# A change to a kernel

A Trainium2 kernel in raw Bass. Each change is traced through the code before it is run; then its result is given, and at the end why.

## The inputs

From the reference program:

~~~python
D_MODEL = 1024
BATCH = 1
SEQ = 512
DEPTH = 2
MIX_WIDTH = 2 * D_MODEL
RET_WIDTH = MIX_WIDTH // 4
SSD_WIDTH = MIX_WIDTH // 2
FOX_WIDTH = MIX_WIDTH // 4
RET_HEAD_DIM = 128
RET_HEADS = RET_WIDTH // RET_HEAD_DIM
SSD_HEAD_DIM = 64
SSD_HEADS = SSD_WIDTH // SSD_HEAD_DIM
SSD_GROUPS = 2
SSD_STATE = 128
CONV_K = 4
CONV_DIM = SSD_WIDTH + 2 * SSD_GROUPS * SSD_STATE
FOX_HEAD_DIM = 64
FOX_HEADS = FOX_WIDTH // FOX_HEAD_DIM
CHUNK = 128
Q_BLOCK = 128
ROPE_BASE = 10000.0
EPS = 1e-6
IN_SIZES = (RET_WIDTH, RET_WIDTH, RET_WIDTH, RET_WIDTH,
            CONV_DIM, SSD_HEADS, SSD_WIDTH,
            FOX_WIDTH, FOX_WIDTH, FOX_WIDTH, FOX_WIDTH,
            FOX_HEADS)
N_IN = sum(IN_SIZES)
IN_OFFSETS = tuple(int(v) for v in np.cumsum(IN_SIZES)[:-1])
HEAD_DIM = 64
N_A_LAYERS = DEPTH // 2
N_B_LAYERS = DEPTH - N_A_LAYERS
MEM_LEN = 256
MEM_HEADS = 4
MEM_W = MEM_HEADS * HEAD_DIM
RWKV_HEADS = (D_MODEL - MEM_W) // HEAD_DIM
RWKV_W = RWKV_HEADS * HEAD_DIM
def setup_inputs(seed=0):
    out = dict(first_inputs(seed))
    for name, value in second_inputs(seed + 1).items():
        if name != "x":
            out[name + "_2"] = value
    return out
def setup_inputs(seed=0):
    import zlib
    import numpy as np
    out = dict(_drawn_inputs(seed))
    spreads = {}
    factors = {'norm_g': 4.22,
     'conv_b': 5.12,
     'ssd_norm_g': 6.94,
     'b_forget': 2.754,
     'ffn_pre_norm_2': 4.432,
     'mix_norm_2': 3.249,
     'ffn_post_norm_2': 5.507,
     'mem_norm_2': 8.0,
     'mem_q_norm_2': 8.0,
     'mem_k_norm_2': 8.0,
     'a_w_up_2': 4.86,
     'a_a0_2': 3.374,
     'a_kk_scale_2': 56.28,
     'a_k_a_2': 5.947,
     'a_lnx_g_2': 36.013,
     'a_lnx_b_2': 64.0,
     'b_q_norm_2': 8.0,
     'kv_norm_2': 8.0,
     'kv_k_norm_2': 8.0,
     'rel_bias_2': 13.362}
    for name, (base, spread) in spreads.items():
        noise = np.random.default_rng([zlib.crc32(name.encode()), seed]).standard_normal(out[name].shape)
        drawn = base * np.exp(spread * noise) if base else spread * noise
        out[name] = __import__('jax').numpy.asarray(drawn.astype(out[name].dtype))
    for name, factor in factors.items():
        out[name] = (out[name] * factor).astype(out[name].dtype)
    return out
~~~

## The kernel

This version passes the check below. Parts that the changes do not touch are left out, as marked.

~~~python
from contextlib import ExitStack, contextmanager
import numpy as np
import concourse.bass as bass
from concourse import mybir
F32 = mybir.dt.float32
F32R = mybir.dt.float32r
U32 = mybir.dt.uint32
I32 = mybir.dt.int32
ALU = mybir.AluOpType
ACT = mybir.ActivationFunctionType
AX_X = mybir.AxisListType.X
P = 128
T = 512
NT = T // P
D = 1024
KD = D // P
DEPTH = 2
# ... lines 18 to 22 left out
SSD_HEADS, SSD_DIM = 16, 64
SSD_GROUPS = 2
FOX_HEADS, FOX_DIM = 8, 64
# ... lines 26 to 29 left out
DTF_F = 32
NDTF = 64
# ... lines 32 to 39 left out
MEM = 256
# ... lines 41 to 43 left out
DIL_HEADS = 4
# ... lines 45 to 49 left out
TWO_PI = 2 * np.pi
C1 = 6.28125
# ... lines 52 to 57 stand in the diff
FOX_TILES = 16
def vec_columns():
    at, out = 0, {}
# ... lines 61 to 91 left out
    pick = (row % NDTF == np.arange(NDTF)).astype(float)
# ... lines 93 to 116 left out
    at, where, arrays = 0, {}, []
# ... lines 118 to 146 left out
class Signal:
    def __init__(self, handle, total=0):
        self.handle, self.total, self.base = handle, total, total
    def inc(self, k=1):
        self.total += k
        return self.handle, k
    def ge(self, n):
        return self.handle, self.base + n
    def so_far(self):
        return self.handle, self.total
class Share:
    def __init__(self, signal, n):
        self.handle, self.start = signal.handle, signal.total
        signal.total += n
    def inc(self, k=1):
        return self.handle, k
    def ge(self, n):
# ... lines 164 to 169 stand in the diff
def weave(programs):
    heads = [[next(p, None), n, p] for n, p in enumerate(programs)]
    while True:
        left = [h for h in heads if h[0] is not None]
# ... lines 174 to 178 left out
    def sp(self, sp):
        return ()
# ... lines 181 to 188 left out
class Core:
    def __init__(self, nc, ctx, dram):
        self.nc, self.dram, self.ctx = nc, dram, ctx
# ... lines 192 to 201 left out
        self.aux = [ctx.enter_context(nc.psum_tensor(f"aux{s}", [P, T], F32)) for s in range(4)]
# ... lines 203 to 213 left out
        self.at = at
# ... lines 215 to 217 left out
    def place(self, name, shape, kb, dtype=F32):
        return self.nc.alloc_sbuf_tensor_at(name, shape, dtype, offset=self.at + int(kb * 1024))
    def sb(self, name, shape, dtype=F32, ctx=None):
        return (ctx or self.ctx).enter_context(self.nc.sbuf_tensor(name, shape, dtype))
    def sig(self, name):
        if name not in self.signals:
            if self.spare:
                handle, total = self.spare.pop()
            else:
                handle, total = self.ctx.enter_context(self.nc.semaphore(name)), 0
# ... lines 228 to 233 left out
    def share(self, name, n):
        return Share(self.sig(name), n)
    def c(self, name, rows=P):
        at, n = CONST[name]
        return self.const[0:rows, at:at + n]
    def r(self, name):
        at, n = CONST[name]
        return self.rounded[:, at:at + n]
    def v(self, name, j=0, rows=P):
        at, _ = VEC[name]
        return self.vec[0:rows, at + j:at + j + 1]
    def vs(self, name):
        at, n = VEC[name]
# ... lines 247 to 279 left out
    def occupy(self, pe, bank, n=1):
# ... lines 281 to 284 left out
        tensor, at, k = self.stream[g]
# ... lines 286 to 298 left out
NORM_AT, NORM_LATE = 4.2, 10.0
X_AT, S_AT = -64, -48
class Segment:
    def __init__(self, count, moving, reader, n=T, ready=None, after=None, pause=0.0, late=0.0,
                 banks=None, step=None, release=None):
        self.count, self.moving, self.reader = count, moving, reader
        self.n, self.ready, self.after, self.pause, self.late = n, ready, after, pause, late
        self.banks, self.step, self.release = banks, step, release
class Linear(Stage):
    def __init__(self, core, segments, at=0.0):
        self.core, self.tiles, self.taken, self.starts, self.banks = core, [], [], [], []
# ... lines 310 to 326 left out
        core.piece = g
    def freed_count(self, engine):
        done = self.core.freed[engine]
# ... lines 330 to 404 left out
        self.core, self.tiles_before = core, tiles_before
# ... lines 406 to 414 left out
    def __init__(self, body, free=None):
        self.body, self.free_there = body, free
# ... lines 417 to 425 left out
    def __init__(self, dst, rstd, ready, made=None):
        self.dst, self.rstd, self.ready, self.made = dst, rstd, ready, made
# ... lines 428 to 435 left out
    def __init__(self, scale, then=None, after=None, factor=None):
        self.scale, self.then, self.after, self.factor = scale, then, after, factor
# ... lines 438 to 442 left out
        core, x = self.core, self.core.x
# ... lines 444 to 469 left out
    def __init__(self, core, gains, pairs, square_gains=(None,), squares=None):
        self.core, self.gains, self.pairs, self.square_gains = core, gains, pairs, square_gains
        self.squares = squares or [core.squares[:, 6 + i, :] for i in range(2)]
# ... lines 473 to 477 left out
        core, x = self.core, self.core.x
# ... lines 479 to 486 left out
        core, x = self.core, self.core.x
# ... lines 488 to 494 left out
        core = self.core
# ... lines 496 to 510 left out
    def __init__(self, core, at, summed, dst, bank=None, in_bank=False):
        self.core, self.start, self.summed, self.dst = core, at, summed, dst
        self.bank = bank or core.aux[0]
        self.src = core.ss[0]
        self.in_bank = in_bank
        self.total = core.share("rstd_total", 0 if in_bank else 1)
        self.rooted, self.inverted, self.spread, self.made = (
            core.share("rstd_" + s, 1) for s in ("root", "inverse", "spread", "made"))
    def pe(self, pe):
        core, bank = self.core, self.bank
        def sums():
            yield self.start
            pe.wait_ge(*self.summed)
            for t in range(NT):
                mm = pe.matmul(bank[:, t:t + 1], self.src[:, t * P:(t + 1) * P], core.c("ones")[:, 0:1], start=True,
                               stop=True)
            mm.then_inc(*self.total.inc())
        def spreads():
            yield self.start + 2.6
            pe.wait_ge(*self.inverted.ge(1))
            for t in range(NT):
                mm = pe.matmul(bank[:, t * P:(t + 1) * P], column(core.norm_small[:, t:t + 1]), core.c("ident"),
                               start=True, stop=True)
            mm.then_inc(*self.spread.inc())
        return (spreads(),) if self.in_bank else (sums(), spreads())
    def act(self, act):
        core = self.core
# ... lines 538 to 544 left out
        core = self.core
# ... lines 546 to 556 left out
    def __init__(self, core, at, summed, apply_at):
        self.core, self.start, self.summed, self.apply_at = core, at, summed, apply_at
        self.total, self.rooted, self.step, self.spread, self.made, self.applied = (
            core.share("rstd_" + s, n) for s, n in (("total", 1), ("root", 2), ("step", 5), ("spread", 2), ("made", 2),
                                                    ("applied", KD)))
    def pe(self, pe):
        core = self.core
# ... lines 564 to 582 left out
        core = self.core
        small = core.norm_small
# ... lines 585 to 612 left out
        core = self.core
        small = core.norm_small
# ... lines 615 to 628 left out
    def __init__(self, ffn, first, h):
        self.ffn, self.first_pair, self.h = ffn, first, h
# ... lines 631 to 663 left out
    def __init__(self, core, op, ready, rstd, rstd_ready, then=None, last=None, after=None, late=NORM_LATE):
# ... lines 665 to 669 left out
        for kind, c in FF_ORDER:
# ... lines 671 to 682 left out
def column(ap, n=P):
    return bass.AP(ap.tensor, ap.offset, [list(ap.ap[0]), [0, n]])
class Startup(Stage):
    def __init__(self, core):
        self.core = core
# ... lines 688 to 691 left out
        self.step, self.rows = core.share("angle_step", 16), core.share("ones_row_made", 1)
# ... lines 693 to 778 left out
            def step(ins):
                nonlocal n
                n += 1
                ins.then_inc(*self.step.inc())
                dve.wait_ge(*self.step.ge(n))
# ... lines 784 to 820 left out
    def __init__(self, core, jobs, rows, slots, sums, cond, at, pace, issuer, apart=0.0):
        self.apart = apart
        self.core, self.jobs, self.slots, self.sums, self.cond = core, jobs, slots, sums, cond
# ... lines 824 to 828 left out
        self.landed = [core.share(f"ada_landed{i}", 16 * len(range(i, chunks, m))) for i in range(m)]
# ... lines 830 to 833 left out
        l, kind = self.jobs[job]
# ... lines 835 to 849 left out
    def sp(self, sp):
        return (self.loads(("sp", sp)),)
# ... lines 852 to 912 left out
class NormIn(Stage):
    def __init__(self, core, l, rstd_ready, mod_ready, at=0.0, shift_late=0.0):
        self.core, self.l, self.start, self.shift_late = core, l, at, shift_late
        self.rstd_ready, (self.scale_ready, self.shift_ready) = rstd_ready, mod_ready
        self.src, self.hi, self.lo = (core.share("norm_" + s, KD) for s in ("src", "hi", "lo"))
    def dve(self, dve):
        core = self.core
# ... lines 920 to 928 left out
        def lows():
            for j in range(KD):
                yield self.start + self.shift_late + 1.4 * j + 0.5
                dve.wait_ge(*self.hi.ge(j + 1))
                dve.scalar_tensor_tensor(out=core.op[1][:, j, :], in0=core.squares[:, j, :],
                                         scalar=core.mod[:, self.l, j:j + 1],
                                         in1=core.op[0][:, j, :].bitcast(F32), op0=ALU.add,
                                         op1=ALU.subtract).then_inc(*self.lo.inc())
        return scaled(), lows()
    def act(self, act):
        def highs():
            core = self.core
            for j in range(KD):
# ... lines 942 to 945 left out
                act.activation(core.op[0][:, j, :], core.squares[:, j, :], ACT.Identity,
                               bias=core.mod[:, self.l, j:j + 1]).then_inc(*self.hi.inc())
# ... lines 948 to 952 left out
def at(buf, j, lo=0, hi=T):
    return buf[:, j, lo:hi]
class Convolution(Reader):
    def __init__(self, core, l, xbc, sums):
        self.core, self.l, self.xbc, self.sums = core, l, xbc, sums
        self.summed, self.done, self.tap = (core.share("conv_" + s, n) for s, n in (
            ("summed", NXBC), ("done", NXBC), ("tap", 2 * NXBC)))
# ... lines 960 to 963 left out
    def act(self, act, u, bank, end, done):
# ... lines 965 to 970 left out
        act.activation(self.sums[:, u % 2, :], bank, ACT.Identity, scale=self.weight(3, j),
                       bias=self.core.v(f"conv_b{self.l}", j)).then_inc(self.core.freed["act"].handle, 1)
# ... lines 973 to 976 left out
    def dve(self, dve, u, bank, end, done):
        j = self.tile(u)
        yield end + 2.4
        sums = self.sums[:, u % 2, :]
        dve.wait_ge(*self.free(u))
        for k in (2, 1, 0):
            if k < 2:
                dve.wait_ge(*self.tap.ge(2 * u + 2 - k))
            ins = dve.scalar_tensor_tensor(out=sums, in0=self.xbc[:, j, k:k + T], scalar=self.weight(k, j),
# ... lines 986 to 992 stand in the diff
        self.xbc = core.place("ssd_in", [P, NXBC, CONV_K - 1 + T], 0)
        self.out = self.xbc[:, :, CONV_K - 1:CONV_K - 1 + T]
# ... lines 995 to 1001 stand in the diff
        self.sums = core.place("conv_sums", [P, 2, T], X_AT + 8)
        self.xdt = core.squares[:, :, :].rearrange("p (b k) t -> p b (k t)", b=NT)
        self.cum = mixed[0:NDTF, 0:4, :]
        self.conv = Convolution(core, l, self.xbc, self.sums)
        self.units = [(pair, b) for pair in range(SSD_HEADS // 2) for b in range(NT)]
        n = len(self.units)
# ... lines 1008 to 1018 stand in the diff
        core, mixed, banks = self.core, self.mixed, self.core.acc[0:2]
# ... lines 1020 to 1024 left out
        self.t0, self.tx, self.tm, self.pace = (linear.starts[first], linear.starts[first + 1],
                                                linear.starts[first + 3], pace)
        self.first_tile = linear.freed_of(first)
    class SoftIn(Reader):
        def __init__(self, ssd):
            self.ssd = ssd
        def act(self, act, u, bank, end, done):
# ... lines 1032 to 1037 left out
            act.activation(s.w[0], bank[0:NDTF, :], ACT.Identity, scale=s.core.c("sign", NDTF),
                           bias=s.tiny[0:NDTF, 0:1]).then_inc(s.core.freed["act"].handle, 1)
    def act(self, act):
        core, (z, e, lw, d), tiny = self.core, self.w, self.tiny
        def soft():
# ... lines 1043 to 1046 left out
            yield self.t0 + 9.0
            act.wait_ge(*self.z_made.ge(1))
            act.activation(e, e, ACT.Exp, scale=-1.0).then_inc(*self.exped.inc())
# ... lines 1050 to 1069 stand in the diff
                yield self.pair_time(pair) + 3.0
                act.wait_ge(*self.gated.ge(pair + 1))
# ... lines 1072 to 1074 left out
    def visit(self, u, lag=0.0):
        return self.tm + 2 * self.pace * (u // 2) + (u % 2) * lag
    def pair_time(self, pair):
        return self.visit(NT * pair + NT) + 0.6
    def dve(self, dve):
        core, (z, e, lw, d), tiny = self.core, self.w, self.tiny
        def soft():
            n = 0
            def step(ins):
                nonlocal n
                n += 1
                ins.then_inc(*self.step.inc())
                dve.wait_ge(*self.step.ge(n))
# ... lines 1088 to 1091 left out
            yield self.t0 + 8.0
            dve.wait_ge(*self.first_tile)
            dve.scalar_tensor_tensor(out=e, in0=z, scalar=-1.0, in1=z, op0=ALU.mult,
                                     op1=ALU.max).then_inc(*self.z_made.inc())
# ... lines 1096 to 1102 stand in the diff
            dve.tensor_scalar(d, lw, -1.0, None, ALU.add).then_inc(*self.dt_ready.inc())
            yield self.t0 + 16.0
            dve.wait_ge(*self.exped.ge(2))
# ... lines 1106 to 1115 left out
            for b, at in enumerate((32.4, 38.0, 43.6, 43.6)):
                yield self.t0 + at
                dve.tensor_tensor_scan(self.cum[0:SSD_HEADS, b, b * P:T], ones16[:, b * P:T],
                                       d[0:SSD_HEADS, b * P:T], 0.0, ALU.mult, ALU.add
                                       ).then_inc(*self.cum_made.inc())
            yield self.t0 + 49.2
            dve.tensor_tensor_scan(self.cum[DTF_F:DTF_F + FOX_HEADS, 0, :],
# ... lines 1123 to 1140 stand in the diff
                if k == 9:
                    dve.wait_ge(*self.kept.ge(2))
                bank, at = core.aux[k % 4], self.CB_AT
                if k < 9:
                    g, b = divmod(k - 1, NT)
                    dve.tensor_copy(self.cb[g][:, at[b]:at[b] + T - b * P], bank[:, 0:T - b * P]
                                    ).then_inc(*self.kept.inc())
                else:
                    g, b = divmod(k - 9, NT)
                    dve.tensor_tensor(
                        self.xdt[:, b, g * T:(g + 1) * T].rearrange("p (h d) -> p h d", d=SSD_DIM),
                        bank[:, :].rearrange("p (h d) -> p h d", d=SSD_DIM),
                        rep(self.dt_tok[:, b, 8 * g:8 * g + 8], SSD_DIM), ALU.mult).then_inc(*self.kept.inc())
        def heads():
            cb, at = self.cb, self.CB_AT
            for u, (pair, b) in enumerate(self.units):
                n = T - b * P
                yield self.visit(u, 2.4) + 3.0
# ... lines 1159 to 1165 stand in the diff
            out, mixed = self.out, self.mixed
            for pair in range(8):
# ... lines 1168 to 1172 left out
                dve.wait_ge(*self.skipped.ge(pair + 1))
# ... lines 1174 to 1179 stand in the diff
            for pair in range(8):
# ... lines 1181 to 1186 left out
                else:
# ... lines 1188 to 1194 stand in the diff
        return max(self.t0 + 76.0 + 7.2 * ((k - 9) // NT), self.tx + 5.6 * (8 + 4 * ((k - 9) // NT)) + 10.0) + 1.8 * ((k - 9) % NT)
    def pe(self, pe):
        core, (z, e, lw, d) = self.core, self.w
        def prepare():
# ... lines 1199 to 1202 left out
            pe.wait_ge(*self.cum_made.ge(NT + 1))
# ... lines 1204 to 1208 left out
            for k in range(1, self.PREP):
# ... lines 1210 to 1219 left out
                else:
# ... lines 1221 to 1223 left out
                    for j in range(4):
# ... lines 1225 to 1245 stand in the diff
                if b == 0 and pair < len(self.banks_free):
                    pe.wait_ge(*self.banks_free[pair])
                if b == 0 and pair >= 2:
                    pe.wait_ge(*self.skipped.ge(pair - 1))
                pe.wait_ge(*self.weighted.ge(u + 1))
# ... lines 1251 to 1260 stand in the diff
        n = len(srcs)
        self.hi, self.lo = core.share("split_tile_hi", n), core.share("split_tile_lo", n)
# ... lines 1263 to 1271 left out
    def dve(self, dve):
        def lows():
            for j, src in enumerate(self.srcs):
# ... lines 1275 to 1277 left out
                if self.gain:
                    ins = dve.scalar_tensor_tensor(out=self.pair[1][:, j, :], in0=src, scalar=self.gain(j),
                                                   in1=hi, op0=ALU.mult, op1=ALU.subtract)
                else:
                    ins = dve.tensor_tensor(self.pair[1][:, j, :], src, hi, ALU.subtract)
                ins.then_inc(*self.lo.inc())
        return (lows(),)
    def time(self, j):
        return self.start + self.pace * j
    def ready(self, k):
        return self.lo.ge(k + 1)
class Attention(Stage):
    at, ready = None, ()
    def __init__(self, core, units, banks, probs, probs_t, small):
        self.core, self.units, self.probs, self.probs_t, self.small = core, units, probs, probs_t, small
        self.score_banks, self.turn_banks, self.out_banks = banks
        n = len(units)
        self.scored, self.maxed, self.exped, self.turned, self.copied, self.summed, self.kept, self.inverted = (
            core.share("att_" + s, n) for s in ("scored", "maxed", "exped", "turned", "copied", "summed", "kept",
                                                "inverted"))
# ... lines 1298 to 1303 left out
    def pe(self, pe):
        core, units, probs = self.core, self.units, self.probs
        def scores():
            for u, unit in enumerate(units):
# ... lines 1308 to 1313 left out
                if u >= 2:
                    pe.wait_ge(*self.exped.ge(u - 1))
# ... lines 1316 to 1320 left out
        def turns():
            for u, unit in enumerate(units):
                yield self.t(u, 4.0)
                pe.wait_ge(*self.exped.ge(u + 1))
# ... lines 1325 to 1329 left out
                mm.then_inc(*self.turned.inc())
# ... lines 1331 to 1342 left out
    def act(self, act):
        def exps():
            for u, unit in enumerate(self.units):
# ... lines 1346 to 1352 left out
                act.activation(self.probs[:, u % 2, 0:n], self.score_banks[u % 2][:, 0:n], ACT.Exp,
                               bias=self.top(u), accum_out=self.total(u)).then_inc(*self.exped.inc())
        def copies():
            for u, unit in enumerate(self.units):
                n = unit["keys"]
                yield self.t(u, 5.2)
                act.wait_ge(*self.turned.ge(u + 1))
# ... lines 1360 to 1364 left out
    def dve(self, dve):
        small = self.small
        def maxima():
            for u, unit in enumerate(self.units):
                yield self.t(u, 1.2)
                dve.wait_ge(*self.scored.ge(u + 1))
                if u >= 4:
                    dve.wait_ge(*self.exped.ge(u - 3))
                dve.tensor_reduce(self.top(u), self.score_banks[u % 2][:, 0:unit["keys"]], AX_X,
                                  ALU.max, negate=True).then_inc(*self.maxed.inc())
        def results():
            m = len(self.out_banks)
            for u, unit in enumerate(self.units):
# ... lines 1378 to 1383 left out
                dve.wait_ge(*self.exped.ge(u + 1))
# ... lines 1385 to 1391 left out
class Turns(Stage):
    def __init__(self, core, name, units, banks, body):
        self.core, self.units, self.banks, self.body = core, units, banks, body
        self.turned, self.taken = core.share(name + "_turned", len(units)), core.share(name + "_taken", len(units))
    def pe(self, pe):
        def turns():
            m = len(self.banks)
            for u, srcs in enumerate(self.units):
# ... lines 1400 to 1407 left out
                mm.then_inc(*self.turned.inc())
        return (turns(),)
    def dve(self, dve):
        def results():
            for u in range(len(self.units)):
# ... lines 1413 to 1416 left out
                dve.wait_ge(*self.turned.ge(u + 1))
# ... lines 1418 to 1421 left out
class Fox:
    def __init__(self, core, ssd, mixed, gate_free):
        self.core, self.ssd, self.mixed, self.gate_free = core, ssd, mixed, gate_free
        self.q, self.k = core.place("fox_q", [P, 4, T], X_AT), core.place("fox_k", [P, 4, T], X_AT + 8)
        self.v = core.place("fox_v", [P, 4, T], 16.125)
        self.v_tok = core.place("fox_vtok", [P, NT, T], 8)
# ... lines 1428 to 1434 stand in the diff
        q = Copies(lambda act, j, bank: act.activation(self.q[:, j, :], bank, ACT.Copy, scale=HD ** -0.5),
                   lambda: [ssd.kept.ge(2)])
# ... lines 1437 to 1440 left out
    def times(self, linear, first, start, pace):
        ssd = self.ssd
# ... lines 1443 to 1445 left out
        self.heads.start, self.heads.pace = start + 9.0, pace
        self.heads.ready = [self.turn_v.done(), ssd.skipped.ge(8)]
# ... lines 1448 to 1450 left out
        self.heads.gated_by = self.gates.made
    def stages(self):
        return self.turn_v, self.heads, self.gates
# ... lines 1454 to 1461 stand in the diff
        self.units = [(j, t) for j in range(FOX_HEADS // 2) for t in range(NT)]
# ... lines 1463 to 1474 stand in the diff
        def scores():
            for u, (j, t) in enumerate(self.units):
                n = (t + 1) * P
                yield self.time(u, 0.0)
# ... lines 1479 to 1494 stand in the diff
                for e in range(2):
                    yield self.time(u + 1, -0.04 + 0.01 * e)
# ... lines 1497 to 1502 left out
                    mm.then_inc(*self.turned.inc())
        def values():
            for u, (j, t) in enumerate(self.units):
# ... lines 1506 to 1509 left out
                for b in range(t + 1):
                    for e in range(2):
                        h = 2 * j + e
                        mm = pe.matmul(self.bank(j)[half[e], t * P:(t + 1) * P], self.v_tok[:, b, h * HD:(h + 1) * HD],
                                       self.probs_t[u % 2][:, e, b * P:(b + 1) * P], start=(b == 0), stop=(b == t),
                                       skip_group_check=True)
                mm.then_inc(*self.summed.inc())
        return scores(), turns(), values()
    def act(self, act):
        core = self.core
        def exps():
            for u, (j, t) in enumerate(self.units):
# ... lines 1522 to 1533 stand in the diff
                for e in range(2):
                    yield self.time(u + 1, 0.8 + 0.6 * e)
                    if u >= 2 and e == 0:
                        act.wait_ge(*self.summed.ge(u - 1))
                    act.wait_ge(*self.turned.ge(2 * u + e + 1))
# ... lines 1539 to 1541 left out
    def dve(self, dve):
        core, small = self.core, self.small
        def maxima():
# ... lines 1545 to 1553 stand in the diff
                    yield self.time(u, 3.6 + 0.7 * e)
                    inv, probs = small[:, u % 2, 4 + e:5 + e], self.probs[:, u % 2, e, 0:(t + 1) * P]
                    dve.wait_ge(*self.exped.ge(2 * u + e + 1))
                    dve.reciprocal(inv, small[:, u % 2, 2 + e:3 + e]).then_inc(*self.inverted.inc())
                    dve.wait_ge(*self.inverted.ge(2 * u + e + 1))
                    dve.tensor_scalar(probs, probs, inv, None, ALU.mult).then_inc(*self.scaled.inc())
# ... lines 1560 to 1568 left out
class Gates(Stage):
    def __init__(self, core, tiles):
        self.tiles, self.made = tiles, core.share("gates_made", len(tiles))
# ... lines 1572 to 1579 left out
class Ret(Stage):
    def __init__(self, core, mixed):
        self.core, self.mixed = core, mixed
        self.qk = core.squares
        self.v = core.place("ret_v", [P, RET_HEADS, T], 0)
        self.v_tok = core.place("ret_vtok", [P, NT, RET_HEADS * P], 64)
# ... lines 1586 to 1591 left out
        self.swapped, self.cosed, self.sined, self.turned = (core.share("rot_" + s, n) for s in (
            "swapped", "cos", "sin", "done"))
        self.units = [(h, jt) for h in range(RET_HEADS) for jt in range(NT)]
# ... lines 1595 to 1600 left out
        v, v_tok = self.v, self.v_tok
# ... lines 1602 to 1624 left out
    def sp(self, sp):
        def load():
            yield self.start
            sp.wait_ge(*self.fox.done())
            sp.dma_start(self.decay[:, :, :], self.core.dram["decay"]).then_inc(*self.loaded.inc(16))
        return (load(),)
# ... lines 1631 to 1758 left out
    def __init__(self, core, src):
        self.core, self.src = core, src
        self.loaded = core.share("x_back", 16)
    def sp(self, sp):
        def load():
            yield self.start
            for count in self.free:
                sp.wait_ge(*count)
            sp.dma_start(self.core.x[:, :, :], self.src).then_inc(*self.loaded.inc(16))
        return (load(),)
class Store(Stage):
    def __init__(self, core, dst, freed, at, name, wait):
        self.core, self.dst, self.freed, self.start, self.wait = core, dst, freed, at, wait
        self.stored = core.share(name, 16 * KD)
# ... lines 1773 to 1787 left out
    def __init__(self, core, p, rstd, ready):
        self.p, self.rstd, self.ready = p, rstd, ready
        self.diff = [core.squares[:, 6 + i, :] for i in range(2)]
        self.cleared = core.share("rw_cleared", 1)
        self.diffed, self.shifted = core.share("rw_diffed", NSHIFT), core.share("rw_shifted", NSHIFT)
# ... lines 1793 to 2308 left out
        def step(ins):
            nonlocal steps
            steps += 1
            ins.then_inc(*self.step.inc())
            dve.wait_ge(*self.step.ge(steps))
# ... lines 2314 to 2513 left out
    def __init__(self, core, name, srcs, bank, square, factor, eps, finish):
        self.core, self.srcs, self.bank, self.square, self.factor = core, srcs, bank, square, factor
        self.eps, self.finish = eps, finish
        n = len(srcs)
        self.squared, self.meaned, self.rooted, self.inverted, self.made = (
            core.share(name + "_" + s, n) for s in ("squared", "mean", "rooted", "inverse", "made"))
# ... lines 2520 to 2605 left out
    def __init__(self, of):
        self.of = of
# ... lines 2608 to 2681 left out
    def __init__(self, core, name, groups, sums, spread, square, factor, eps, finish):
        self.core, self.groups, self.sums, self.spread, self.square = core, groups, sums, spread, square
        self.factor, self.eps, self.finish = factor, eps, finish
        self.n = sum(len(g) for g in groups)
        self.squared, self.summed, self.spreaded, self.made = (
            core.share(name + "_" + s, self.n) for s in ("squared", "summed", "spread", "made"))
        self.rooted, self.inverted = (core.share(name + "_" + s, len(groups)) for s in ("rooted", "inverse"))
# ... lines 2689 to 2752 left out
    def __init__(self, core, name, units, banks, probs, probs_t, small, copier):
        self.core, self.units, self.probs, self.probs_t, self.small = core, units, probs, probs_t, small
        self.score_banks, self.turn_banks, self.out_banks = banks
        self.copier = copier
        n = len(units)
        self.scored, self.maxed, self.exped = (core.share(f"{name}_{s}", 2 * n) for s in ("scored", "maxed", "exped"))
        self.turned, self.copied, self.summed, self.kept, self.inverted = (
            core.share(f"{name}_{s}", n) for s in ("turned", "copied", "summed", "kept", "inverted"))
# ... lines 2761 to 3178 left out
    def sp(self, sp):
        def load():
            yield self.start - 8.0
            for count in self.raw_free:
                sp.wait_ge(*count)
            sp.dma_start(self.raw[:, :, :], self.core.dram["mem"]).then_inc(*self.landed.inc(16))
        return (load(),)
# ... lines 3186 to 3245 left out
class FirstLayer:
# ... lines 3247 to 3274 left out
    def times(self, linear, first):
        core, ssd, fox, ret = self.core, self.ssd, self.fox, self.ret
# ... lines 3277 to 3293 left out
        self.spill.free = [fox.heads.scored.ge(2 * len(fox.heads.units))]
        self.before = [self.rstd.ready(), self.spill.loaded.ge(16)]
    def stages(self):
# ... lines 3297 to 3303 stand in the diff
    def ada(name, rows, kbs):
        return [core.place(f"{name}{i}", [P, rows, D], kb) for i, kb in enumerate(kbs)]
# ... lines 3306 to 3547 left out
def kernel(**inputs):
# ... lines 3549 to 3568 left out
    dram = {n: nc.dram_tensor(f"in_{n}", v.shape, mybir.dt.from_np(v.dtype), kind="ExternalInput").ap()
            for n, v in arrays.items()}
# ... lines 3571 to 3576 stand in the diff
    out = run.results[0]["out"]
    return np.ascontiguousarray(out.transpose(1, 0, 2).reshape(D, T).T)[None]
~~~

## The check

Each version is built for the chip and then run in the instruction-level simulator with its race detector on. The run must end, and the outputs must be finite and agree with the reference within bounds. A version can fail by a data race, a semaphore race, a deadlock, NaN or inf, wrong values, a read of memory that it has not written, or a refusal by the build. The simulator fills memory that was never written with NaN and refuses most reads of bytes that still belong to an earlier tile. The race detector takes semaphore waits and drains, with what follows from them, as order. Queue order serves between TensorE's matmuls and transposes, except in the row-tile case below; on another engine it does not order a compute instruction's write after an earlier compute instruction's read, whatever the distance. It also counts as data races, when nothing orders them, two engines on one PSUM bank and 32-partition quadrant, reads included; two matmuls from different row tiles of one tiling mode into one bank and quadrant; and two Pool instructions in which different Q7 cores both read or both write the same 16 partitions, the cores being counted from each operand's start partition. A wait on an engine's compute instruction covers its earlier compute instructions. Most reads of SBUF or PSUM bytes last written under another tensor's name are refused, padding included.

## Change 1, to the kernel above

~~~diff
--- before.py
+++ after.py
@@ -52,6 +52,7 @@
 C2 = float(np.float32(np.round((TWO_PI - C1) * 2 ** 22) / 2 ** 22))
 C3 = float(np.float32(TWO_PI - C1 - C2))
 ROUND = 1.5 * 2.0 ** 23
+FAR = 3.0e38
 DECAY_SCALE = -float(np.exp(-0.5))
 RET_TILES = 16
 SSD_TILES = NXBC + 8 + 1
@@ -164,6 +165,8 @@
         return self.handle, self.start + n
 def rep(ap, n):
     return bass.AP(ap.tensor, ap.offset, [*[list(d) for d in ap.ap], [0, n]])
+def spread_rows(ap):
+    return bass.AP(ap.tensor, ap.offset, [[0, P], *[list(d) for d in ap.ap]])
 def tiled(ap, n):
     first, *rest = [list(d) for d in ap.ap]
     return bass.AP(ap.tensor, ap.offset, [first, [0, n], *rest])
@@ -986,7 +989,7 @@
                                            in1=sums, op0=ALU.mult, op1=ALU.add)
             ins.then_inc(*(self.tap if k else self.summed).inc())
 class Ssd(Stage):
-    EX, PREP = 3, 17
+    PREP = 17
     CB_AT = [0, T, 2 * T - P, 3 * T - 3 * P]
     def __init__(self, core, l, mixed, spilled):
         self.core, self.l, self.mixed, self.spilled = core, l, mixed, spilled
@@ -995,7 +998,7 @@
         self.dt_tok = core.place("ssd_dt", [P, NT, NDTF], 24.25)
         self.ncum = core.place("ssd_ncum", [P, NT, NDTF], 25.25)
         self.tiny = core.place("ssd_tiny", [P, 4], 26.25)
-        self.ex = [core.place(f"ssd_ex{i}", [P, 2, T], kb) for i, kb in enumerate((32, 36, 26.5))]
+        self.ex = [core.place(f"ssd_ex{b}", [P, 2, T - b * P], kb) for b, kb in enumerate((32, 36, 26.5, 39))]
         self.cb = [core.place(f"ssd_cb{g}", [P, 4 * T - 6 * P], kb) for g, kb in enumerate((76, 81))]
         soft = core.place("ssd_soft", [P, 4, T], X_AT)
         self.w = [soft[0:NDTF, i, :] for i in range(4)]
@@ -1008,11 +1011,12 @@
         self.bias_made, self.soft, self.z_made, self.exped, self.dt_ready, self.cum_made = (
             core.share("soft_" + s, k) for s, k in (("bias", 1), ("act", 1), ("z", 1), ("exp", 2), ("w", 1),
                                                     ("cum", NT + 1)))
-        self.step, self.cum_hi, self.cum_lo = (core.share(s, k) for s, k in (
-            ("soft_step", 11), ("cum_hi", 1), ("cum_lo", 1)))
+        self.step = core.share("soft_step", 10)
         self.made, self.kept = core.share("prep_made", self.PREP), core.share("prep_kept", self.PREP + 1)
-        self.spread, self.exps = (core.share("ssd_" + s, 2 * n) for s in ("spread", "exp"))
+        self.exps, self.masked = core.share("ssd_exp", 2 * n), core.share("ssd_masked", n)
+        self.landed = [core.share(f"ssd_cum_landed{b}", 16 * (n // NT)) for b in range(NT)]
         self.weighted, self.done = (core.share("ssd_" + s, n) for s in ("weighted", "summed"))
+        self.stored = core.share("cum_stored", 16)
         self.skipped, self.gated, self.squared, self.summed = (core.share("ssd_" + s, 8) for s in (
             "skipped", "gated", "squared", "square_sum"))
     def segments(self, ready, pause):
@@ -1050,20 +1054,12 @@
             yield self.t0 + 13.0
             act.wait_ge(*self.dt_ready.ge(1))
             act.activation(lw, lw, ACT.Ln).then_inc(*self.exped.inc())
-            yield self.t0 + 51.0
-            act.wait_ge(*self.cum_made.ge(NT + 1))
-            act.activation(core.cum[0:NDTF, :, :], self.cum, ACT.Copy).then_inc(*self.cum_hi.inc())
         def decays():
             for u, (pair, b) in enumerate(self.units):
-                n = T - b * P
                 for e in range(2):
                     yield self.visit(u, 2.4) + 1.4 + 0.7 * e
-                    if u >= self.EX and e == 0:
-                        act.wait_ge(*self.done.ge(u - self.EX + 1))
-                    if u == self.EX - 1 and e == 0 and self.banks_free:
-                        act.wait_ge(*self.banks_free[0])
-                    act.wait_ge(*self.spread.ge(2 * u + e + 1))
-                    act.activation(self.ex[u % self.EX][:, e, 0:n], core.aux[2 * (u % 2) + e][:, 0:n], ACT.Exp,
+                    act.wait_ge(*self.masked.ge(u + 1))
+                    act.activation(self.ex[b][:, e, :], self.ex[b][:, e, :], ACT.Exp, scale=-1.0,
                                    bias=self.ncum[:, b, 2 * pair + e:2 * pair + e + 1]).then_inc(*self.exps.inc())
         def squares():
             for pair in range(8):
@@ -1096,7 +1092,6 @@
             yield self.t0 + 8.1
             step(dve.memset(self.cum, 0.0))
             dve.wait_ge(*self.soft.ge(1))
-            step(dve.tensor_scalar(tiny[0:NDTF, 1:2], tiny[0:NDTF, 1:2], -1.0, None, ALU.mult))
             yield self.t0 + 12.0
             dve.wait_ge(*self.exped.ge(1))
             step(dve.tensor_scalar(lw, e, 1.0, None, ALU.add))
@@ -1123,18 +1118,13 @@
                                    core.ones_row[DTF_F:DTF_F + FOX_HEADS, :],
                                    d[DTF_F:DTF_F + FOX_HEADS, :], 0.0, ALU.mult,
                                    ALU.add).then_inc(*self.cum_made.inc())
-            yield self.t0 + 54.8
-            dve.wait_ge(*self.cum_hi.ge(1))
-            dve.tensor_tensor(core.cum[NDTF:P, :, :], self.cum, core.cum[0:NDTF, :, :].bitcast(F32),
-                              ALU.subtract).then_inc(*self.cum_lo.inc())
         def prepared():
             yield self.t0 + 60.4
             dve.wait_ge(*self.made.ge(1))
             dve.tensor_copy(self.dt_tok[:, :, :].rearrange("p b c -> p (b c)"),
                             core.aux[0][:, 0:NT * NDTF]).then_inc(*self.kept.inc())
-            dve.tensor_scalar(self.ncum[:, :, :].rearrange("p b c -> p (b c)"),
-                              core.aux[0][:, NT * NDTF:2 * NT * NDTF], -1.0, None,
-                              ALU.mult).then_inc(*self.kept.inc())
+            dve.tensor_copy(self.ncum[:, :, :].rearrange("p b c -> p (b c)"),
+                            core.aux[0][:, NT * NDTF:2 * NT * NDTF]).then_inc(*self.kept.inc())
             for k in range(1, self.PREP):
                 yield self.prep_time(k) + 1.5
                 dve.wait_ge(*self.made.ge(k + 1))
@@ -1159,7 +1149,7 @@
                 dve.wait_ge(*self.exps.ge(2 * u + 2))
                 if u == 0:
                     dve.wait_ge(*self.kept.ge(self.PREP + 1))
-                ex = self.ex[u % self.EX][:, :, 0:n]
+                ex = self.ex[b][:, :, :]
                 dve.tensor_tensor(ex, ex, tiled(cb[pair // 4][:, at[b]:at[b] + n], 2), ALU.mult
                                   ).then_inc(*self.weighted.inc())
         def outputs():
@@ -1174,6 +1164,25 @@
                 dve.tensor_tensor(mixed[:, SSD_T + pair, :], out[:, pair, :], mixed[:, SSD_T + pair, :],
                                   ALU.mult).then_inc(*self.gated.inc())
         return soft(), prepared(), heads(), outputs()
+    def sp(self, sp):
+        core, cum = self.core, self.core.dram["cum"][self.l]
+        def store():
+            yield self.t0 + 52.0
+            sp.wait_ge(*self.cum_made.ge(NT + 1))
+            sp.dma_start(cum, self.cum).then_inc(*self.stored.inc(16))
+        def spreads():
+            for u, (pair, b) in enumerate(self.units):
+                yield self.visit(u, 2.4) - 5.5
+                if u == 0:
+                    sp.wait_ge(*self.stored.ge(16))
+                    sp.wait_ge(*self.kept.ge(self.PREP + 1))
+                if b == 2 and pair == 0 and self.banks_free:
+                    sp.wait_ge(*self.banks_free[0])
+                if u >= NT:
+                    sp.wait_ge(*self.done.ge(u - NT + 1))
+                sp.dma_start(self.ex[b][:, :, :], spread_rows(cum[2 * pair:2 * pair + 2, b, b * P:T])
+                             ).then_inc(*self.landed[b].inc(16))
+        return store(), spreads()
     def pool(self, pool):
         def sums():
             core = self.core
@@ -1188,7 +1197,14 @@
                     pool.wait_ge(*self.summed.ge(pair))
                     pool.tensor_tensor(core.ss[0][:, :], core.ss[0][:, :], self.out[:, pair, :], ALU.add
                                        ).then_inc(*self.summed.inc())
-        return (sums(),)
+        def masks():
+            for u, (pair, b) in enumerate(self.units):
+                yield self.visit(u, 2.4) + 0.4
+                pool.wait_ge(*self.landed[b].ge(16 * (pair + 1)))
+                ex = self.ex[b][:, :, 0:P]
+                pool.tensor_tensor(ex, ex, tiled(self.core.c("r_neg_k"), 2), ALU.subtract
+                                   ).then_inc(*self.masked.inc())
+        return sums(), masks()
     def prep_time(self, k):
         if k < 9:
             return max(self.t0 + 61.0, self.tx + 34.0) + 1.8 * (k - 1)
@@ -1225,21 +1241,6 @@
                         mm = pe.transpose(bank[:, j * P:(j + 1) * P],
                                           self.out[:, 4 * g + j, b * P:(b + 1) * P], core.c("ident"))
                 mm.then_inc(*self.made.inc())
-        def decays():
-            for u, (pair, b) in enumerate(self.units):
-                n = T - b * P
-                yield self.visit(u, 0.01)
-                if u == 0:
-                    pe.wait_ge(*self.kept.ge(self.PREP + 1))
-                    pe.wait_ge(*self.cum_lo.ge(1))
-                for e in range(2):
-                    if u >= 2:
-                        pe.wait_ge(*self.exps.ge(2 * (u - 2) + e + 1))
-                    h, bank = 2 * pair + e, core.aux[2 * (u % 2) + e]
-                    pe.matmul(bank[:, 0:n], column(core.r("pick")[:, h:h + 1]), core.cum[:, b, b * P:T],
-                              start=True, stop=False)
-                    pe.matmul(bank[:, 0:P], core.r("r_ident"), core.r("r_neg_k"), start=False, stop=True
-                              ).then_inc(*self.spread.inc())
         def heads():
             for u, (pair, b) in enumerate(self.units):
                 yield self.visit(u + 2, 0.01) - 0.03
@@ -1251,10 +1252,10 @@
                 for e in range(2):
                     h = 2 * pair + e
                     mm = pe.matmul(core.acc[2 + pair % 2][e * HD:(e + 1) * HD, b * P:T],
-                                   self.xdt[:, b, h * SSD_DIM:(h + 1) * SSD_DIM], self.ex[u % self.EX][:, e, 0:T - b * P],
+                                   self.xdt[:, b, h * SSD_DIM:(h + 1) * SSD_DIM], self.ex[b][:, e, :],
                                    start=(b == 0), stop=(b == NT - 1))
                 mm.then_inc(*self.done.inc())
-        return prepare(), decays(), heads()
+        return prepare(), heads()
 class Split(Stage):
     def __init__(self, core, srcs, gain, pair):
         self.core, self.srcs, self.gain, self.pair = core, srcs, gain, pair
@@ -1428,7 +1429,7 @@
         v, v_tok = self.v, self.v_tok
         self.turn_v = Turns(core, "fox_v", [[v[:, j, t * P:(t + 1) * P] for j in range(4)] for t in range(NT)],
                             core.aux[2:4], lambda dve, t, bank: dve.tensor_copy(v_tok[:, t, :], bank[:, :]))
-        self.heads = FoxHeads(core, self.q, self.k, v_tok, mixed)
+        self.heads = FoxHeads(core, ssd, self.q, self.k, v_tok, mixed)
         self.gates = Gates(core, [mixed[:, FOX_T + j, :] for j in range(4)])
     def segments(self, step):
         core, ssd, banks = self.core, self.ssd, self.core.acc[0:2]
@@ -1454,8 +1455,9 @@
     def done(self):
         return self.heads.joined.ge(4)
 class FoxHeads(Stage):
-    def __init__(self, core, q, k, v_tok, mixed):
-        self.core, self.q, self.k, self.v_tok, self.mixed = core, q, k, v_tok, mixed
+    def __init__(self, core, ssd, q, k, v_tok, mixed):
+        self.core, self.ssd, self.q, self.k, self.v_tok, self.mixed = core, ssd, q, k, v_tok, mixed
+        self.sums = [core.place(f"fox_cum{i}", [P, 2, T], 64 + 4 * i) for i in range(2)]
         self.probs = core.place("fox_probs", [P, 2, 2, T], 76)
         self.probs_t = [core.place(f"fox_probs_t{i}", [P, 2, T], kb) for i, kb in enumerate((26.5, 84))]
         self.small = core.att_small[:, :].rearrange("p (r c) -> p r c", r=2)
@@ -1463,12 +1465,27 @@
         n = len(self.units)
         self.scored, self.maxed, self.exped, self.scaled, self.turned, self.copied = (
             core.share("fox_" + s, 2 * n) for s in ("scored", "maxed", "exp", "scaled", "turned", "copied"))
+        self.landed = [core.share(f"fox_cum_landed{i}", 32) for i in range(2)]
         self.inverted, self.summed, self.joined = (core.share("fox_" + s, k) for s, k in (
             ("inverse", 2 * n), ("summed", n), ("joined", n // NT)))
     def time(self, u, lag):
         return self.start + self.pace * u + lag
     def bank(self, j):
         return self.core.acc[2 + j % 2]
+    def sp(self, sp):
+        def spreads():
+            cum, ssd = self.core.dram["cum"][self.ssd.l], self.ssd
+            for j in range(FOX_HEADS // 2):
+                yield self.time(0, -9.0 + j) if j < 2 else self.time(NT * (j - 1), 1.0)
+                if j == 0:
+                    sp.wait_ge(*ssd.stored.ge(16))
+                    sp.wait_ge(*ssd.done.ge(len(ssd.units)))
+                elif j >= 2:
+                    sp.wait_ge(*self.maxed.ge(2 * NT * (j - 1)))
+                at = DTF_F + 2 * j
+                sp.dma_start(self.sums[j % 2][:, :, :], spread_rows(cum[at:at + 2, 0, :])
+                             ).then_inc(*self.landed[j % 2].inc(16))
+        return (spreads(),)
     def pe(self, pe):
         core = self.core
         half = (slice(0, HD), slice(HD, P))
@@ -1479,16 +1496,12 @@
                 for count in self.ready if u == 0 else ():
                     pe.wait_ge(*count)
                 if u:
-                    pe.wait_ge(*self.exped.ge(2 * u))
+                    pe.wait_ge(*self.maxed.ge(2 * u))
                 for e in range(2):
                     pe.matmul(core.aux[e][:, 0:n], self.q[half[e], j, t * P:n], self.k[half[e], j, 0:n], start=True,
                               stop=False, skip_group_check=True)
                 for e in range(2):
-                    unpick = core.r("unpick")[:, DTF_F + 2 * j + e:DTF_F + 2 * j + e + 1]
-                    bank = core.aux[e]
-                    pe.matmul(bank[:, 0:n], column(unpick), core.cum[:, 0, 0:n], start=False, stop=False,
-                              skip_group_check=True)
-                    pe.matmul(bank[:, t * P:n], core.r("r_ident"), core.r("r_neg_q"), start=False, stop=True,
+                    pe.matmul(core.aux[e][:, t * P:n], core.r("r_ident"), core.r("r_neg_q"), start=False, stop=True,
                               skip_group_check=True).then_inc(*self.scored.inc())
         def turns():
             for u, (j, t) in enumerate(self.units):
@@ -1522,12 +1535,10 @@
                 n = (t + 1) * P
                 for e in range(2):
                     yield self.time(u, 2.6 + 0.7 * e)
-                    if u >= 2:
-                        act.wait_ge(*self.turned.ge(2 * (u - 2) + e + 1))
                     act.wait_ge(*self.maxed.ge(2 * u + e + 1))
-                    act.activation(self.probs[:, u % 2, e, 0:n], core.aux[e][:, 0:n], ACT.Exp,
-                                   bias=self.small[:, u % 2, e:e + 1], accum_out=self.small[:, u % 2, 2 + e:3 + e]
-                                   ).then_inc(*self.exped.inc())
+                    probs = self.probs[:, u % 2, e, 0:n]
+                    act.activation(probs, probs, ACT.Exp, scale=-1.0, bias=self.small[:, u % 2, e:e + 1],
+                                   accum_out=self.small[:, u % 2, 2 + e:3 + e]).then_inc(*self.exped.inc())
         def copies():
             for u, (j, t) in enumerate(self.units):
                 n = (t + 1) * P
@@ -1545,9 +1556,15 @@
             for u, (j, t) in enumerate(self.units):
                 for e in range(2):
                     yield self.time(u, 1.9 + 0.4 * e)
+                    n = (t + 1) * P
+                    if t == 0 and e == 0:
+                        dve.wait_ge(*self.landed[j % 2].ge(16 * (j // 2 + 1)))
+                    if u >= 2:
+                        dve.wait_ge(*self.turned.ge(2 * (u - 2) + e + 1))
                     dve.wait_ge(*self.scored.ge(2 * u + e + 1))
-                    dve.tensor_reduce(small[:, u % 2, e:e + 1], core.aux[e][:, 0:(t + 1) * P], AX_X, ALU.max,
-                                      negate=True).then_inc(*self.maxed.inc())
+                    dve.tensor_tensor_reduce(self.probs[:, u % 2, e, 0:n], core.aux[e][:, 0:n],
+                                             self.sums[j % 2][:, e, 0:n], -1.0, FAR, ALU.add, ALU.min,
+                                             small[:, u % 2, e:e + 1]).then_inc(*self.maxed.inc())
         def shares():
             for u, (j, t) in enumerate(self.units):
                 for e in range(2):
@@ -3297,7 +3314,6 @@
         return (self.ssd, *self.fox.stages(), *self.ret.stages(), self.of_ssd, self.of_others, self.rstd, self.spill,
                 *self.extra)
 def program(core):
-    core.cum = core.place("cum", [P, NT, T], 64, F32R)
     core.cos, core.sin = core.place("cos", [P, T], 72), core.place("sin", [P, T], 74)
     core.ang, core.ang_k, core.ang_r = core.place("ang", [P, T], 86), core.ss[1], (core.sin, core.cos)
     mixed = core.place("mixed", [P, MIX, T], 32)
@@ -3571,6 +3587,7 @@
     dram["out"] = nc.dram_tensor("out", (P, KD, T), F32, kind="ExternalOutput").ap()
     dram["skew"] = nc.dram_tensor("skew", (12, P, NREL), F32, kind="Internal").ap()
     dram["x_mid"] = nc.dram_tensor("x_mid", (P, KD, T), F32, kind="Internal").ap()
+    dram["cum"] = nc.dram_tensor("cum", (DEPTH, NDTF, NT, T), F32, kind="Internal").ap()
     dram["stream"] = stream
     build(nc, dram)
     run = run_bass_kernel_spmd(nc, [{f"in_{n}": v for n, v in arrays.items()}], core_ids=[0])
~~~

### Trace

1. Hunks in order.
 - `FAR`, `spread_rows` (leading `[0, P]` on a DRAM pattern).
 - `EX` goes. `ex` becomes four tiles by b: 4, 3, 2 and 1 KiB at kb 32, 36, 26.5 and 39.
 - `soft_step` 11 to 10. `cum_hi`, `cum_lo` and `spread` go; `masked`, four `landed` and `stored` arrive.
 - ACT decays: exp in place in `ex`, scale -1.
 - DVE: the negation of `tiny` column 1 goes, the low-part subtract goes, `ncum` is copied without sign.
 - SP: `store` and `spreads`. Pool: `masks`. PE `decays` goes.
 - FoxHeads: `sums` at 64 and 68, SP spreads, fewer score matmuls, `tensor_tensor_reduce` into `probs`, exp in place.
 - `core.cum` at 64 goes; DRAM `cum` arrives.

2. Does the sign still come out? Formerly `ncum = -cum` and the bank held cum_q + mask, giving exp(cum_q + mask - cum_k). The removed step multiplied `tiny[0:NDTF, 1:2]` by -1. The lines that use it (1106 to 1115) are left out, but if it scales the scanned `d`, new cum = -old cum. Then exp(-(cum'_q - mask) + cum'_k) = exp(cum_q + mask - cum_k). That is the old value. One `step(...)` less matches 11 to 10, and n is counted locally.

3. Are the `ex` tiles on live bytes? `mixed` starts at 32 with 2 KiB a tile, so ex0 (32..36), ex1 (36..39) and ex3 (39..40) lie on `mixed` tiles 0 to 3, where `self.cum` lives. The first trip on SP, u=0, has `sp.wait_ge(*self.stored.ge(16))` and `self.kept.ge(self.PREP + 1)`. The store has read `self.cum` by then, and kept covers PE's transposes through `made`. Units 1 to 3 follow in the same SP program behind those waits. ex2 at 26.5..28.5 keeps its `banks_free[0]` wait at b == 2, pair 0, the old u = 2. `tiny` ends below 26.5. The old tiles covered 32..40 and 26.5..30.5, so no new byte is taken.

4. Store contents: `memset(self.cum, 0.0)` covers [64, 4, 512]; scans write rows 0:16 for each b and rows 32:40 in block 0. `cum_made.ge(NT + 1)` is 5: four SSD scans and one fox scan. All bytes of DRAM `cum[l]` are written, shape (64, 4, 512) on both sides.

5. Spread loops. u=0: source rows 0:2, block 0, columns 0:512, giving [128, 2, 512]. u=6 (pair 1, b 2): waits `done.ge(3)`, which is unit 2, the last PE reader of ex2; source rows 2:4, columns 256:512. u=31: `done.ge(28)`, unit 27, the same b=3. ACT, DVE and Pool uses of that unit precede its PE read through `weighted`, `exps`, `masked`. The count per `landed[b]` reaches 16*8 = 128, as shared. Only one DMA per handle is in flight, since the next waits on done; the Trainium skill's DMA page warns against two in flight sharing a semaphore, and that does not occur.

6. Pool mask: waits `landed[b].ge(16 * (pair + 1))`, reads ex columns 0:128 of both heads and `core.c("r_neg_k")`, all SBUF, all starting at partition 0. Q7 cores keep their own partitions. The old code read `core.r("r_neg_k")`; whether `const` holds the same columns is in left-out lines, though both accessors use the same `CONST` entry. ACT reads columns beyond 128 as well; the landed wait precedes masked, so those are ordered too. Heads on DVE and PE then use `self.ex[b]` at width T - b*P, consistent with `at[b]:at[b] + n`.

7. Waits that went with PE `decays`: `kept.ge(PREP + 1)`, `cum_lo` and, from u = 2, `exps`. PE heads still wait `weighted.ge(u + 1)`, and DVE's u=0 waits kept for all of PREP + 1, so `xdt` is complete. Aux banks are no longer used there.

8. Can the new SP waits lock up? Spread u stands at visit(u) - 5.5 and waits for a PE unit at about visit(u - 2). Masks (+0.4), exps (+1.4), weighting (+3.0) and PE at visit(u+2) follow in rising schedule time unless the pace is tiny. Whether weight loads on SP stand behind the u=0 wait and are needed for `kept` depends on left-out lines. No cycle shows in print.

9. Fox, signs. Old score carried `unpick` times cum; new cum has the opposite sign and is added in plain form. `tensor_tensor_reduce(... -1.0, FAR, ALU.add, ALU.min, small)` reads naturally as out = -(score + cum'), accumulator = min from 3e38, that is minus the maximum. ACT gives exp(-out + small) = exp(score + cum' - max). The mask in the bank makes out large positive, so exp is 0. The argument order is not stated in print. One PSUM and one SBUF input is legal for VectorE, whose limit is one PSUM tensor input.

10. Fox sums. j=0 waits stored and `ssd.done` 32; j=1 is behind it. j=2 waits `maxed.ge(8)`, all of j=0; j=3 waits 16, all of j=1. DVE waits `landed[j % 2]` at 16, 16, 32, 32, and the share is 32. Rows 32 + 2j, block 0, all 512 columns were written. Bytes 64..72 were `core.cum` until this change.

11. Who writes 64..72 afterwards? `ret_vtok` is 8 KiB at 64. Its writer's waits are left out. Formerly it had to come after PE's last fox score; now the last reader is DVE's unit 15. If the PE turn it follows stands after fox turns(15), then `turned` follows scaled, exped and maxed, which covers the read. `aux[2:4]` style banks and `fox.done()` in the decay load point that way, but the line is not printed.

12. `probs` at 76..84 overlaps `cb` at 76..86, and DVE now writes what DVE earlier read, which queue order does not order. DVE's first trip waits `landed[0]`, SP waited `done.ge(32)`, and PE waited all weighted. The order exists through semaphores.

13. Reuse: unit 2, e=0 waits `turned.ge(1)`, which is PE's read of unit 0's probs; this covers scaled, exped and the `small` columns as well. Scores u wait `maxed.ge(2u)`: the bank now has only DVE readers, so that is enough. ACT's dropped turned wait follows from maxed. DVE maxima u waits for turns(u-2), placed at time(u-1), before scores(u-1)'s successors; shares(u-2) come earlier on DVE. No loop.

14. Weighing: no printed line fails. The riskiest new access is the DMA spread into ex0 over `self.cum`, closed by `sp.wait_ge(*self.stored.ge(16))`. What remains is the unseen `ret_vtok` wait (a race) and SP load order (a hang). The forecast is a pass.

Verdict before the run: it passes the check (chance of passing: 71 in 100).

### Result

The version passed the check.

## Why change 1 passed

A near version was refused by the build:

~~~text
AssertionError: tensor_tensor on nc.gpsimd: max with in0 dt.float32, in1 dt.float32 and out dt.float32 has no Pool-engine datapath: with a floating-point out the Pool engine runs only pow, or add, subtract and mult on floating-point inputs (neuron-cc: NCC_IBIR766 "the Pool engine only supports pow/add/subtract/mult for float TensorTensor", or NCC_IXCG966 / NCC_IXCG083 when in0 is a 32- or 64-bit integer); use nc.vector.tensor_tensor
  line 280, in run: @block.gpsimd
  line 282, in _: weave([p for s in stages for p in s.pool(pool)])
  line 180, in weave: head[0] = next(head[2], None)
  line 1207, in clamps: pool.tensor_tensor(ex, ex, rep(self.ncum[:, b, 2 * pair:2 * pair + 2], P), ALU.max
~~~

From that version to this one (the hunks that bear on the fault; 2 others are left out):

~~~diff
--- before.py
+++ after.py
@@ -1134,8 +1134,6 @@
                 if k < 9:
                     g, b = divmod(k - 1, NT)
-                    ins = dve.tensor_tensor(self.cb[g][:, at[b]:at[b] + P], bank[:, 0:P], core.c("incl"), ALU.mult)
-                    if b < NT - 1:
-                        ins = dve.tensor_copy(self.cb[g][:, at[b] + P:at[b] + T - b * P], bank[:, P:T - b * P])
-                    ins.then_inc(*self.kept.inc())
+                    dve.tensor_copy(self.cb[g][:, at[b]:at[b] + T - b * P], bank[:, 0:T - b * P]
+                                    ).then_inc(*self.kept.inc())
                 else:
                     g, b = divmod(k - 9, NT)
@@ -1200,12 +1198,12 @@
                     pool.tensor_tensor(core.ss[0][:, :], core.ss[0][:, :], self.out[:, pair, :], ALU.add
                                        ).then_inc(*self.summed.inc())
-        def clamps():
+        def masks():
             for u, (pair, b) in enumerate(self.units):
                 yield self.visit(u, 2.4) + 0.4
                 pool.wait_ge(*self.landed[b].ge(16 * (pair + 1)))
                 ex = self.ex[b][:, :, 0:P]
-                pool.tensor_tensor(ex, ex, rep(self.ncum[:, b, 2 * pair:2 * pair + 2], P), ALU.max
-                                   ).then_inc(*self.clamped.inc())
-        return sums(), clamps()
+                pool.tensor_tensor(ex, ex, tiled(self.core.c("r_neg_k"), 2), ALU.subtract
+                                   ).then_inc(*self.masked.inc())
+        return sums(), masks()
     def prep_time(self, k):
         if k < 9:
~~~

The place that could most easily have broken is the new Pool step on the diagonal block of each unit's spread sums. The rule comes from the near version's message: with a floating-point out, Pool's `tensor_tensor` runs only pow, or add, subtract and mult on floating-point inputs. The near version called `ALU.max` there, in `clamps`, and the build refused it. This version's `pool.tensor_tensor(ex, ex, tiled(self.core.c("r_neg_k"), 2), ALU.subtract` stays inside the permitted list, with both operands in SBUF.

The same line keeps the values right. ACT applies `scale=-1.0` afterwards, so subtracting a negative mask makes future keys' exponents strongly negative and their exponentials vanish. The near version instead kept the exponent bounded with max and cut the triangle out of `cb` by `core.c("incl")`; with the mask in `ex`, the plain `dve.tensor_copy(self.cb[g]...` suffices.

Order holds by semaphores: `stored.ge(16)` and `kept.ge(self.PREP + 1)` before the first load over `self.cum`, `done.ge(u - NT + 1)` before each reuse, then `landed[b]`, `masked`, `exps`, `weighted`.

The trace in hindsight. The forecast was right. The pass rests most on steps 3 and 5, which close the reuse of the `ex` tiles, and on steps 9, 10 and 12 for Fox. Step 6 checked memory, start partitions and columns of the Pool instruction but not whether Pool has `ALU.subtract` in float, the very point on which the near version was refused; the trace therefore missed the nearest risk.

Steps 2, 6, 8 and 11 rested on left-out lines: the use of `tiny`, the contents of `const`, SP load order and the writer of `ret_vtok`. Step 9 guessed the argument order of `tensor_tensor_reduce`. The pass settles these for the simulator; a run on a chip is not run.

To carry over. When an elementwise `tensor_tensor` with a floating-point out moves to Pool, check its operation against Pool's floating-point `tensor_tensor` list (pow, add, subtract, mult), as well as its memory and its waits; a mask subtracted before a negated exponential can then stand in for a max clamp and a later multiply.
